# A change to a kernel

A Trainium2 kernel in raw Bass. Each change is traced through the code before it is run; then its result is given, and at the end why.

## The inputs

From the reference program:

~~~python
D_MODEL = 1024
BATCH = 1
SEQ = 256
DEPTH = 2
CTX_LEN = 256
GRID_W = 64
Q_BLOCK = 128
ROPE_THETA = 10000.0
EPS = 1e-6
MLA_HEADS = 6
MLA_Q_RANK = 256
MLA_KV_RANK = 128
MLA_NOPE = 64
MLA_ROPE = 32
MLA_V = 64
MLA_WIDTH = MLA_HEADS * MLA_V
GQA_HEADS = 6
GQA_KV_HEADS = 2
GQA_HEAD_DIM = 64
GQA_WIDTH = GQA_HEADS * GQA_HEAD_DIM
CONV_CH = 256
CONV_K = 31
MIX_WIDTH = MLA_WIDTH + GQA_WIDTH + CONV_CH
L_MLA_KV = 0
L_MLA_KR = L_MLA_KV + MLA_KV_RANK
L_GQA_K = L_MLA_KR + MLA_ROPE
L_GQA_V = L_GQA_K + GQA_KV_HEADS * GQA_HEAD_DIM
KV_COLS = L_GQA_V + GQA_KV_HEADS * GQA_HEAD_DIM
OFF_MLA_Q = 0
OFF_KV = OFF_MLA_Q + MLA_Q_RANK
OFF_GQA_Q = OFF_KV + KV_COLS
OFF_CONV = OFF_GQA_Q + GQA_WIDTH
OFF_GATE = OFF_CONV + 2 * CONV_CH
IN_COLS = OFF_GATE + MIX_WIDTH
N_MIXERS = 3
DA_HEADS = 8
DA_HEAD_DIM = 64
DA_V_DIM = 2 * DA_HEAD_DIM
ROPE_F = DA_HEAD_DIM // 4
FN_GROUPS = 8
FN_GROUP_DIM = D_MODEL // FN_GROUPS
HY_ORDER = 2
HY_EMB = 33
HY_BANDS = (HY_EMB - 1) // 2
def setup_inputs(seed=0):
    out = dict(first_inputs(seed))
    for name, value in second_inputs(seed + 1).items():
        if name != "x":
            out[name + "_2"] = value
    return out
def setup_inputs(seed=0):
    import zlib
    import numpy as np
    out = dict(_drawn_inputs(seed))
    spreads = {}
    factors = {'ctx': 3.001,
     'norm_w': 5.288,
     'b_mod': 4.539,
     'mla_q_norm': 7.526,
     'mla_kv_norm': 8.0,
     'gqa_q_norm': 8.0,
     'gqa_k_norm': 8.0,
     'conv_dw_b': 8.0,
     'conv_ln_w': 8.0,
     'conv_ln_b': 8.0,
     'conv_pw_b': 8.0,
     'norm1_g_2': 8.0,
     'norm2_g_2': 3.69,
     'attn_lq1_2': 5.543,
     'attn_lk1_2': 8.0,
     'attn_subln_g_2': 8.0,
     'fnet_b_o_2': 7.095,
     'final_g_2': 2.839}
    for name, (base, spread) in spreads.items():
        noise = np.random.default_rng([zlib.crc32(name.encode()), seed]).standard_normal(out[name].shape)
        drawn = base * np.exp(spread * noise) if base else spread * noise
        out[name] = __import__('jax').numpy.asarray(drawn.astype(out[name].dtype))
    for name, factor in factors.items():
        out[name] = (out[name] * factor).astype(out[name].dtype)
    return out
~~~

## The kernel

This version passes the check below. Parts that the changes do not touch are left out, as marked.

~~~python
from contextlib import ExitStack
import math
import numpy as np
import concourse.bass as bass
from concourse import mybir
F32 = mybir.dt.float32
F32R = mybir.dt.float32r
I32 = mybir.dt.int32
U32 = mybir.dt.uint32
ALU = mybir.AluOpType
ACT = mybir.ActivationFunctionType
AX_X = mybir.AxisListType.X
P = 128
D = 1024
KT = D // P
LAT = 256
TOK = 512
EPS = 1e-6
# ... lines 19 to 21 left out
QK = NOPE + ROPE
GQA_D = 64
# ... lines 24 to 30 left out
FF_TILES = D_FF // P
EXPERTS = 8
# ... lines 33 to 37 left out
RING = 4
# ... lines 39 to 42 left out
FF_CHUNKS = D_FF // 512
MODS2_FIRST, MODS3_FIRST = 6, 6
R_NORM, R_N1, R_N2, R_FB, R_FINAL, R_FINAL2, R_C, R_BMOD, R_ADA, R_ALL = 0, 2, 4, 6, 7, 8, 9, 13, 19, 31
# ... lines 46 to 52 stand in the diff
    t[:, T_ONES:T_ONES + P] = 1.0
    i = np.arange(P)
# ... lines 55 to 80 left out
    for h in range(2):
        t[:, T_DFTC + h * LAT:T_DFTC + (h + 1) * LAT] = norm * np.cos(b[h * P:(h + 1) * P])
        t[:, T_DFTS + h * LAT:T_DFTS + (h + 1) * LAT] = -norm * np.sin(b[h * P:(h + 1) * P])
    t[:, T_IOTA:T_IOTA + 256] = np.arange(256)
    t[:, T_UPPER:T_UPPER + P] = (i[:, None] < i[None, :])
    t[:, T_SEL] = i % 32 == 0
# ... lines 87 to 92 stand in the diff
    def __init__(self):
        self.g = 0
    def next(self):
        b, n = self.g % 8, self.g // 8
        self.g += 1
        return b, n
    def skip(self, n):
        self.g += n
# ... lines 101 to 127 left out
def build(nc, a, table, out, dumps=None):
    chunks = weight_chunks(a)
    index = {}
    for i, (name, _) in enumerate(chunks):
        index.setdefault(name, []).append(i)
    landed_at, total = [], [0] * RING
    for i, (_, parts) in enumerate(chunks):
# ... lines 135 to 137 left out
    with ExitStack() as ctx:
        def sb(name, shape, dt=F32):
            return ctx.enter_context(nc.sbuf_tensor(name, shape, dt))
        def sem(name):
            return ctx.enter_context(nc.semaphore(name))
        S_SCRATCH = 21400
        with ExitStack() as under:
            ring, H, modrow, scratch = [under.enter_context(nc.sbuf_tensor(name, shape, F32)) for name, shape in (
# ... lines 146 to 148 left out
        X = sb("X", [P, KT, TOK])
        tab = sb("tab", [P, T_ALL])
# ... lines 151 to 153 left out
        mod = [sb(f"mod{m}", [P, (24, 24, 48, 48)[m], 2]) for m in range(4)]
        cond = sb("cond", [P, 2, KT, 32])
        root = sb("root", [P, 4, 48])
        scale_col = sb("scale_col", [P, KT, 2])
        router = sb("router", [P, KT, EXPERTS])
# ... lines 159 to 210 left out
        HN_LO = H_r[:, :].rearrange("p (k t) -> p k t", k=KT)[:, :, 0:LAT]
        HN_HI = H_r[:, :].rearrange("p (k t) -> p k t", k=KT)[:, :, LAT:TOK]
# ... lines 213 to 245 left out
        bank = [ctx.enter_context(nc.psum_tensor(f"bank{b}", [P, 512], F32)) for b in range(8)]
# ... lines 247 to 252 left out
        bank_ready = [sem(f"bank_ready{b}") for b in range(8)]
        bank_taken = [sem(f"bank_taken{b}") for b in range(8)]
# ... lines 255 to 265 left out
        act_chain = sem("act_chain")
        dve_chain = sem("dve_chain")
# ... lines 268 to 273 stand in the diff
        h_ready = sem("h_ready")
        h_hi_ready = sem("h_hi_ready")
# ... lines 276 to 328 left out
        def norm_params(i):
            return [(TOK, 0, 1, 0, R_NORM), (TOK, 1, 1, 0, R_NORM + 1), (LAT, None, None, None, R_FINAL),
                    (TOK, 2, 1, 0, R_N1), (LAT, 2, 4, 3, R_N2), (LAT, 3, 1, 0, R_N1 + 1),
                    (LAT, 3, 4, 3, R_N2 + 1), (LAT, None, None, None, R_FINAL2)][i]
        def squares(i):
            if i == 5:
                return H[:, :, LAT:TOK]
            return view(10752 if i < 5 else 12288, KT, TOK)
        def layer_specs(l):
            nq = queries(l)
# ... lines 339 to 367 left out
        FF_HALVES = [(f"{w}.{c}", half) for c in range(FF_CHUNKS) for half in range(2) for w in ("w1", "w3")]
# ... lines 369 to 435 left out
        def _(sp):
# ... lines 437 to 463 left out
        def _(pool):
            chained = [0]
            def link(ins):
                chained[0] += 1
                ins.then_inc(pool_chain, 1)
                pool.wait_ge(pool_chain, chained[0])
# ... lines 470 to 472 left out
            for l in range(2):
# ... lines 474 to 476 left out
                product = H[:, 6, 0:queries(l)].rearrange("p (s t) -> p s t", s=ns)
# ... lines 478 to 492 left out
            with pool.Fori(0, passes) as j:
                for h in range(HALVES):
                    pool.wait_ge(hi_ready, j * HALVES + (SPLIT_BEFORE + h + 1))
                    own = slice(DVE_SHARE, HALF)
                    nc.gpsimd.tensor_tensor(low_half(h)[:, own], raw_half(h)[:, own],
                                            HI_PARTS[h % HI_RING][:, own].bitcast(F32), ALU.subtract).then_inc(lo_rest_ready, 1)
        @block.tensor
        def _(pe):
# ... lines 501 to 507 stand in the diff
                    m.then_inc(release.pop(0), 1)
                return m
            def split_product(out_, w, x_, first, last):
                product(out_, w[0], x_[0], first, False)
                product(out_, w[0], x_[1], False, False)
                return product(out_, w[1], x_[0], False, last)
            def start():
                b, n = t.next()
# ... lines 516 to 524 stand in the diff
                i = taken_chunks[0]
                assert chunks[i][0] == name, (chunks[i][0], name)
                taken_chunks[0] += 1
# ... lines 528 to 530 left out
            def transposes(parts):
                b, _ = start()
                for dst, src, n in parts(bank[b]):
                    m = nc.tensor.transpose(dst, src, ident[0:n, 0:n])
                m.then_inc(bank_ready[b], 1)
            def mod_first(m, c):
                s, w = chunk(f"mod{m}.{c}")
                b, _ = start()
# ... lines 539 to 542 left out
                last.then_inc(bank_ready[b], 1)
# ... lines 544 to 546 left out
            def mod_pair(what, mc):
# ... lines 548 to 552 left out
                else:
                    rb, rn = row_turn[mc]
                    b, _ = start()
                    pe.wait_ge(bank_taken[rb], rn + 1)
                    for j in range(4):
                        last = nc.tensor.matmul(bank[b][:, 2 * j:2 * j + 2], modrow[:, c % 2, P * j:P * j + P],
# ... lines 559 to 574 stand in the diff
                spread_roots([(None, 0, 1, norm_params(i)[0])])
            def spread_roots(specs):
                counts["roots"] += 1
                pe.wait_ge(root_ready, counts["roots"])
                for c0, (_, _, nb, n) in zip(spec_columns(specs)[0], specs):
                    b, _ = start()
# ... lines 581 to 586 left out
                    last.then_inc(bank_ready[b], 1)
            def sums_of_squares(specs):
                b, _ = start()
                for c0, (tiles, red, nb, n) in zip(spec_columns(specs)[0], specs):
                    for tt in range(n // P):
                        for k, sq in enumerate(tiles):
# ... lines 593 to 613 stand in the diff
                release.append(weights_used[s])
                s, w = chunk("in.kv", width=C_GQ - C_GK)
                columns(w, 0, P, hall)
                b, _ = start()
# ... lines 618 to 621 left out
                last.then_inc(bank_ready[b], 1)
# ... lines 623 to 678 left out
                for what, u in attention_steps((24, 12)[l], FILL[l]):
# ... lines 680 to 686 left out
                    if what == "scores":
                        for i in range(2):
                            b, _ = start()
# ... lines 690 to 697 left out
                            m.then_inc(bank_ready[b], 1)
                    else:
# ... lines 700 to 706 left out
                        if qt == 1:
                            b, _ = start()
# ... lines 709 to 721 left out
                            last.then_inc(bank_ready[b], 1)
# ... lines 723 to 765 left out
            norm(2)
            pe.wait_ge(ctx2_landed, 16)
# ... lines 768 to 780 stand in the diff
                if tt == 0:
                    s, w = chunk(f"qkv{4 + c}")
# ... lines 783 to 796 left out
            for what, u in attention_steps(2 * DA_HEADS, FILL[2]):
                if what.startswith("mod"):
                    mod_pair(what, u)
                elif what == "scores":
                    h, qt = u // 2, u % 2
                    for i in range(2):
                        b, _ = start()
                        r = slice(64 * i, 64 * i + 64)
                        product(bank[b][:, :], Q2[r, h, P * qt:P * qt + P], K2[r, h, :], True, True)\
                            .then_inc(bank_ready[b], 1)
                elif what == "values":
# ... lines 808 to 812 left out
                    if qt == 1:
                        b, _ = start()
# ... lines 815 to 817 left out
                        last.then_inc(bank_ready[b], 1)
# ... lines 819 to 824 left out
            for c in range(2):
                s, w = chunk(f"wo{c}")
                for j in range(4):
# ... lines 828 to 834 stand in the diff
                if name.startswith("w2"):
                    if name == "w2.0" and half == 0:
                        pe.wait_ge(hidden_lo_ready, FF_TILES)
                    if half == 0:
                        b, _ = start()
# ... lines 840 to 843 left out
                    if half:
                        last.then_inc(bank_ready[b], 1)
                else:
# ... lines 847 to 852 stand in the diff
                release.append(hi_used)
                if half:
# ... lines 855 to 865 stand in the diff
                last.then_inc(bank_ready[b], 1)
            for g in range(KT):
                pe.wait_ge(bank_taken[f_turns[g][0]], f_turns[g][1] + 1)
                group([(FG[:, g, tt, P * part:P * part + P],
# ... lines 870 to 874 left out
            for c in range(2):
                s, w = chunk(f"fo{c}")
                for j in range(4):
# ... lines 878 to 886 stand in the diff
            group([(ones, MASK[:, 0, :]), (upper, MASK[:, 1, :])], lambda bk: bk[:, 0:EXPERTS])
            group([(MASK[:, tt, :], tab[:, T_ONES:T_ONES + 1]) for tt in range(2)], lambda bk: bk[0:EXPERTS, 0:1])
# ... lines 889 to 892 left out
            b, _ = start()
            nc.tensor.matmul(bank[b][0:1, 0:OVER], tab[0:EXPERTS, T_PART:T_PART + 1], SELR[0:EXPERTS, :],
                             start=True, stop=True)
            nc.tensor.matmul(bank[b][0:1, 3:4], tab[0:EXPERTS, T_ONES:T_ONES + 1], OVR[0:EXPERTS, :],
                             start=True, stop=True).then_inc(bank_ready[b], 1)
# ... lines 898 to 921 left out
            with pe.Fori(0, passes) as j:
                halves = iter(half_chunks())
                def half_products(kind_, i_, parts, last):
                    h, _, kind, i, _ = next(halves)
# ... lines 926 to 1001 left out
        def _(act):
            t = Turns()
            chained = [0]
            counts = {"scaled": 0}
            def link(ins):
                chained[0] += 1
                ins.then_inc(act_chain, 1)
                act.wait_ge(act_chain, chained[0])
            act.dma_start(tab[:, :], table).then_inc(table_landed, 16)
            for dst, src in small_loads[::2]:
                act.dma_start(dst, src).then_inc(vectors_landed, 16)
            def take(func, dst, src, b, n, **kw):
                act.wait_ge(bank_ready[b], n + 1)
                nc.scalar.activation(dst, src, func, **kw).then_inc(bank_taken[b], 1)
            def copy_and_square(dst, dsq, src, b, n):
                act.wait_ge(bank_ready[b], n + 1)
                nc.scalar.activation(dst, src, ACT.Copy)
                nc.scalar.activation(dsq, src, ACT.Square).then_inc(bank_taken[b], 1)
            def mod_step(what, mc):
                b, n = t.next()
# ... lines 1022 to 1040 stand in the diff
                    norm_squares(i, written)
                rb, rn = t.next()
                if m is None:
                    return
                for k in range(KT):
                    if k < KT - 1:
                        counts["scaled"] += 1
                        act.wait_ge(scaled_ready, counts["scaled"])
                    else:
                        act.wait_ge(bank_taken[rb], rn + 1)
                    if i == 4:
                        nc.scalar.activation(HN_HI[:, k, :], H[:, k, 0:LAT], ACT.Identity,
                                             bias=mod[m][:, shift * KT + k, 0:1]).then_inc(h_hi_ready, 1)
                        continue
                    for s, t0, t1 in streams(n_tok):
                        last = nc.scalar.activation(H[:, k, t0:t1], H[:, k, t0:t1], ACT.Identity,
                                                    bias=mod[m][:, shift * KT + k, s:s + 1])
                    last.then_inc(h_ready, 1)
# ... lines 1059 to 1070 left out
            def layer1(l):
                nq = queries(l)
# ... lines 1073 to 1081 left out
                for j in range(3):
                    b, n = t.next()
                    copy_and_square(QG[:, j, 0:nq], SQ[:, 4 + j, 0:nq], bank[b][:, 0:nq], b, n)
                for c in range(2):
                    b, n = t.next()
                    if c:
# ... lines 1088 to 1094 stand in the diff
                        t.skip(6)
                    b, n = t.next()
                    take(ACT.Silu, GATE[:, j, 0:nq], bank[b][:, 0:nq], b, n)
# ... lines 1098 to 1112 left out
                def exps(u, turns):
                    _, _, _, keys = unit1(l, u)
                    act.wait_ge(max_ready, 24 * l + u + 1)
                    for i, (b, n) in enumerate(turns):
                        nc.scalar.activation(PR[:, u % 2, i, 0:keys], bank[b][:, 0:keys], ACT.Exp,
                                             scale=QK ** -0.5 if unit1(l, u)[0] < 3 else GQA_D ** -0.5,
                                             bias=nbias[:, u % 2, i:i + 1], accum_out=rsum[:, u % 2, i:i + 1])\
# ... lines 1120 to 1141 left out
                b, n = t.next()
                act.wait_ge(bank_taken[b], n + 1)
# ... lines 1144 to 1150 stand in the diff
                for c in range(2):
                    last = nc.scalar.activation(CONV[:, c, 0:nq], CONV[:, c, 0:nq], ACT.Silu,
                                                bias=svec[:, S_LNB + 2 * l + c:S_LNB + 2 * l + c + 1])
# ... lines 1154 to 1173 left out
            act.wait_ge(bank_ready[x[0][0]], x[0][1] + 1)
# ... lines 1175 to 1192 left out
            def exps2(u, turns):
                act.wait_ge(max_ready, 36 + u + 1)
                for i, (b, n) in enumerate(turns):
                    nc.scalar.activation(PR2[:, u % 2, i, :], bank[b][:, :], ACT.Exp, scale=GQA_D ** -0.5,
                                         bias=nbias[:, u % 2, i:i + 1], accum_out=rsum[:, u % 2, i:i + 1])\
                        .then_inc(bank_taken[b], 1)
            for what, u in attention_steps(2 * DA_HEADS, FILL[2]):
# ... lines 1200 to 1205 left out
                elif what == "values":
# ... lines 1207 to 1211 left out
                        ob, on = t.next()
                    if waiting:
# ... lines 1214 to 1220 stand in the diff
            for n in range(2):
                ff_split(n)
            norm(4, x)
            ff_split(2)
            used, ff_x = [], []
            for n, (name, half) in enumerate(FF_HALVES):
# ... lines 1227 to 1237 left out
                        hidden_high(n // 2)
                elif half:
# ... lines 1240 to 1245 stand in the diff
                if g % 2 == 0:
                    take(ACT.Copy, FG[:, g, :, :], bank[b][:, :].rearrange("p (t d) -> p t d", t=2), b, n)
# ... lines 1248 to 1254 left out
            nc.scalar.activation(EXD, DIF, ACT.Exp).then_inc(expdiff_ready, 1)
# ... lines 1256 to 1303 left out
        def _(dve):
# ... lines 1305 to 1307 left out
            counts = {"roots": 0, "rope": 0}
            mod_last = {}
            def link(ins):
                chained[0] += 1
                ins.then_inc(dve_chain, 1)
                dve.wait_ge(dve_chain, chained[0])
            def ready():
                b, n = t.next()
                dve.wait_ge(bank_ready[b], n + 1)
                return b, n
            def written(b, n):
                dve.wait_ge(bank_taken[b], n + 1)
            def bcast(x_, shape, axis):
                return x_.unsqueeze(axis).broadcast_to(shape)
            def mod_step(what, mc):
# ... lines 1323 to 1326 left out
                b, n = ready()
                part, k0 = c // 2, 4 * (c % 2)
                r = R_BMOD + 3 * m + part if m < 2 else R_ADA + 6 * (m - 2) + part
# ... lines 1330 to 1352 stand in the diff
                    written(*mod_last[m])
                    for s, _, _ in streams(n_tok):
                        last = v.scalar_tensor_tensor(scale_col[:, :, s], mod[m][:, KT * scale:KT * scale + KT, s], 1.0,
# ... lines 1356 to 1364 stand in the diff
                    for s, t0, t1 in streams(n_tok):
                        col = vec[:, k, r:r + 1] if m is None else scale_col[:, k, s:s + 1]
                        dst = X if i == 2 else H
# ... lines 1368 to 1370 left out
                        last.then_inc(bank_taken[rb], 1)
                    elif m is not None:
# ... lines 1373 to 1384 stand in the diff
                    b, n = ready()
                    if x_written:
                        written(*x_written[k])
                    for s, t0, t1 in streams(n_tok):
                        last = v.scalar_tensor_tensor(X[:, k, t0:t1], bank[b][:, t0:t1],
                                                      mod[m][:, KT * part + k, s:s + 1], X[:, k, t0:t1],
# ... lines 1391 to 1396 stand in the diff
                    dve.wait_ge(hi_ready, n + 1)
                    v.tensor_tensor(ff_half(n, ring_r), ff_half(n, ring), ff_high(n).bitcast(F32), ALU.subtract)\
# ... lines 1399 to 1405 left out
            def rotate(x_, rotated, c_, s_, tmp_, b):
                if counts["rope"]:
                    dve.wait_ge(rope_ready, counts["rope"])
                counts["rope"] += 1
                v.tensor_tensor(tmp_, rotated, s_, ALU.mult).then_inc(bank_taken[b], 1)
                link(v.tensor_tensor(x_, x_, c_, ALU.mult))
                return v.tensor_tensor(x_, x_, tmp_, ALU.add)
            def row_max(u, turns, keys, scale):
                for i, (b, n) in enumerate(turns):
                    dve.wait_ge(bank_ready[b], n + 1)
                    last = v.tensor_reduce(nmax[:, u % 2, i:i + 1], bank[b][:, 0:keys], AX_X, ALU.max, negate=True)
                link(last)
                v.tensor_scalar(nbias[:, u % 2, :], nmax[:, u % 2, :], scale, None, ALU.mult).then_inc(max_ready, 1)
            def layer1(l, x_written):
                nq = queries(l)
                ns = nq // LAT
                t.skip(9)
                for c in range(2):
# ... lines 1424 to 1428 left out
                    v.tensor_tensor(UP[:, c, 0:ns, PAD:PAD + LAT],
                                    bank[b][:, 0:nq].rearrange("p (s t) -> p s t", s=ns),
                                    SIG[:, 0:nq].rearrange("p (s t) -> p s t", s=ns), ALU.mult)\
# ... lines 1432 to 1439 stand in the diff
                    last = v.scalar_tensor_tensor(CQ[:, j, 0:nq], CQ[:, j, 0:nq],
                                                  svec[:, S_MQ + 2 * l + j:S_MQ + 2 * l + j + 1], bank[b][:, 0:nq],
                                                  ALU.mult, ALU.mult)
                last.then_inc(bank_taken[b], 1)
                for x_, r, w in [(CKV, S_MKV, TOK), (KG[:, 0, :], S_GK, TOK)] \
                        + [(QG[:, j, 0:nq], S_GQ, nq) for j in range(3)]:
                    b, n = ready()
                    v.scalar_tensor_tensor(x_, x_, svec[:, r + l:r + l + 1], bank[b][:, 0:w],
                                           ALU.mult, ALU.mult).then_inc(bank_taken[b], 1)
# ... lines 1449 to 1484 left out
                for what, u in attention_steps(units, FILL[l]):
# ... lines 1486 to 1500 left out
                    else:
# ... lines 1502 to 1506 left out
                        if qt == 1:
                            b, n = ready()
                            t0 = LAT * stream
                            v.tensor_tensor(H[:, pair, t0:t0 + LAT], bank[b][:, 0:LAT], GATE[:, pair, t0:t0 + LAT],
                                            ALU.mult).then_inc(bank_taken[b], 1)
# ... lines 1512 to 1519 left out
                for c in range(2):
                    last = v.scalar_tensor_tensor(CONV[:, c, 0:nq], bank[b][:, 0:nq], -1.0 / CONV_CH, CONV[:, c, 0:nq],
                                                  ALU.mult, ALU.add)
# ... lines 1523 to 1530 stand in the diff
                                                  svec[:, S_LNW + 2 * l + c:S_LNW + 2 * l + c + 1],
                                                  bank[rb][:, 0:nq], ALU.mult, ALU.mult)
                last.then_inc(bank_taken[rb], 1)
                for c in range(2):
                    b, n = ready()
# ... lines 1536 to 1542 stand in the diff
            v.tensor_tensor(lprod[:, :], lqk[:, 0:4:2], lqk[:, 1:4:2], ALU.mult).then_inc(lam_in, 1)
            b, n = ready()
# ... lines 1545 to 1551 left out
            link(v.tensor_scalar(subg[:, :], svec[:, S_SUB:S_SUB + 1], 1.0 - LAM_INIT, None, ALU.mult))
            x = []
            for k in range(KT):
# ... lines 1555 to 1561 stand in the diff
                    mod_step("mod second", (0, c - 1))
            mod_step("mod second", (0, 5))
            for l in range(2):
                norm(l, x)
                x = layer1(l, x)
            norm(2, x)
            x = []
            for k in range(KT):
# ... lines 1570 to 1575 stand in the diff
                for h in (2 * i, 2 * i + 1):
                    b, n = ready()
                    rotate((Q2 if h < DA_HEADS else K2)[:, h % DA_HEADS, 0:LAT], bank[b][:, 0:LAT], cos, sin,
# ... lines 1579 to 1589 left out
            for what, u in attention_steps(2 * DA_HEADS, FILL[2]):
# ... lines 1591 to 1595 left out
                elif what == "scale":
# ... lines 1597 to 1601 left out
                    link(v.tensor_scalar(PR2[:, s, 1, :], PR2[:, s, 1, :], rinv[:, s, 1:2], None, ALU.mult))
                    v.scalar_tensor_tensor(PR2[:, s, 0, :], PR2[:, s, 0, :], rinv[:, s, 0:1], PR2[:, s, 1, :],
                                           ALU.mult, ALU.add).then_inc(prob_ready, 1)
# ... lines 1605 to 1617 stand in the diff
            ff_low(2)
            ups = [n for n, (name, _) in enumerate(FF_HALVES) if not name.startswith("w2")]
# ... lines 1620 to 1630 left out
                        hidden_low(n // 2)
                ff_low(n + HI_RING)
            def down_lows(k):
# ... lines 1634 to 1640 stand in the diff
            link(v.tensor_tensor(scale_col[:, :, 1], mod[3][:, 2 * KT:3 * KT, 0], vec[:, :, R_FB], ALU.mult))
            for k in range(KT):
                last = v.tensor_scalar(X[:, k, 0:LAT], X[:, k, 0:LAT], scale_col[:, k, 1:2], None, ALU.add)
# ... lines 1644 to 1651 left out
            for g in range(KT):
                if g % 2:
                    b, n = ready()
# ... lines 1655 to 1661 stand in the diff
                b, n = ready()
                v.tensor_copy(LG[:, tt, :], bank[b][:, 0:EXPERTS]).then_inc(bank_taken[b], 1)
            written(b, n)
            v.max(MX[:, 0, :], LG[:, 0, :])
            link(v.max(MX[:, 1, :], LG[:, 1, :]))
            v.tensor_tensor(DIF, MX[:, :, 1], MX[:, :, 0], ALU.subtract).then_inc(diff_ready, 1)
# ... lines 1668 to 1674 left out
            v.tensor_tensor(MASK, OH1, OH2, ALU.add).then_inc(mask_ready, 1)
# ... lines 1676 to 1696 left out
            v.tensor_copy(RNK[0:EXPERTS, :], bank[b][0:EXPERTS, 0:1]).then_inc(bank_taken[b], 1)
            written(b, n)
            v.tensor_scalar(SELR[0:EXPERTS, :], iota[0:EXPERTS, 0:OVER], RNK[0:EXPERTS, :], OVR[0:EXPERTS, :],
                            ALU.is_equal, ALU.mult).then_inc(sel_ready, 1)
# ... lines 1701 to 1719 left out
            def tokens_low(turn):
                for half in range(2):
                    dve.wait_ge(tokens_hi_ready, turn * 2 + (half - 1))
                    ks = slice(4 * half, 4 * half + 4)
                    v.tensor_tensor(HE_LO[:, ks, :], bank[5 + half][:, :].rearrange("p (k s) -> p k s", k=4),
                                    HE[:, ks, :].bitcast(F32), ALU.subtract).then_inc(pass_taken[5 + half], 1)
            pick(0, 0)
            tokens_low(1)
            with dve.Fori(0, passes) as j:
                for what, i in moe_events():
                    if what == "split":
                        dve.wait_ge(hi_ready, j * HALVES + (SPLIT_BEFORE + i + 1))
                        own = slice(0, DVE_SHARE)
                        v.tensor_tensor(low_half(i)[:, own], raw_half(i)[:, own],
                                        HI_PARTS[i % HI_RING][:, own].bitcast(F32), ALU.subtract).then_inc(lo_ready, 1)
# ... lines 1735 to 1742 left out
                    elif what == "multiply":
                        dve.wait_ge(pass_ready[1], j * 7 + (i + 1))
                        dve.wait_ge(pass_taken[0], j * 7 + (i + 2))
                        v.tensor_tensor(HIDDEN, SIL, bank[1][:, :], ALU.mult).then_inc(pass_taken[1], 1)
                    elif what == "hidden":
                        dve.wait_ge(hidden_hi_ready, j * 7 + (FF_TILES + i + 1))
                        v.tensor_tensor(HT_LO[:, i % 2, :, :],
                                        bank[2][:, :].rearrange("p (k s) -> p k s", k=4),
                                        HT[:, i % 2, :, :].bitcast(F32), ALU.subtract).then_inc(pass_taken[2], 1)
# ... lines 1752 to 1793 left out
~~~

## The check

Each version is built for the chip and then run in the instruction-level simulator with its race detector on. The run must end, and the outputs must be finite and agree with the reference within bounds. A version can fail by a data race, a semaphore race, a deadlock, NaN or inf, wrong values, a read of memory that it has not written, or a refusal by the build. The simulator fills memory that was never written with NaN and refuses most reads of bytes that still belong to an earlier tile. The race detector takes semaphore waits and drains, with what follows from them, as order. Queue order serves between TensorE's matmuls and transposes, except in the row-tile case below; on another engine it does not order a compute instruction's write after an earlier compute instruction's read, whatever the distance. It also counts as data races, when nothing orders them, two engines on one PSUM bank and 32-partition quadrant, reads included; two matmuls from different row tiles of one tiling mode into one bank and quadrant; and two Pool instructions in which different Q7 cores both read or both write the same 16 partitions, the cores being counted from each operand's start partition. A wait on an engine's compute instruction covers its earlier compute instructions. Most reads of SBUF or PSUM bytes last written under another tensor's name are refused, padding included.

## Change 1, to the kernel above

~~~diff
--- before.py
+++ after.py
@@ -46,7 +46,7 @@
 S_MQ, S_MKV, S_GQ, S_GK, S_DWB, S_LNW, S_LNB, S_PWB, S_SUB, S_ALL = 0, 4, 6, 8, 10, 14, 18, 22, 26, 27
 T_ID, T_ONES, T_ROT, T_ROT32 = 0, 128, 256, 384
 T_COS, T_SIN, T_COS32, T_SIN32 = 416, 672, 928, 1184
-T_DFT, T_DFTC, T_DFTS, T_IOTA, T_UPPER, T_SEL, T_PART, T_RED, T_ALL = 1440, 1696, 2208, 2720, 2976, 3104, 3106, 3107, 3136
+T_DFT, T_DFTC, T_DFTS, T_IOTA, T_UPPER, T_SEL, T_PART, T_RED, T_EPS, T_ALL = 1440, 1696, 2208, 2720, 2976, 3104, 3106, 3107, 3112, 3136
 def constant_table():
     t = np.zeros((P, T_ALL), np.float32)
     t[:, T_ID:T_ID + P] = np.eye(P)
@@ -87,6 +87,7 @@
     t[:, T_SEL + 1] = i % 32 == 1
     t[:, T_PART] = i
     t[:, T_RED], t[:, T_RED + 1], t[:, T_RED + 2] = 1 / D, 1 / Q_RANK, 1 / P
+    t[:, T_EPS] = EPS
     t[:64, T_RED + 3] = t[64:, T_RED + 4] = 1 / GQA_D
     return t
 class Turns:
@@ -268,6 +269,7 @@
         pool_chain = sem("pool_chain")
         cond_ready = sem("cond_ready")
         squares_ready = sem("squares_ready")
+        sums_ready = sem("sums_ready")
         seed_ready = sem("seed_ready")
         root_ready = sem("root_ready")
         scaled_ready = sem("scaled_ready")
@@ -501,7 +503,7 @@
             t = Turns()
             taken_chunks = [0]
             release = []
-            counts = {"h": 0, "squares": 0, "roots": 0}
+            counts = {"h": 0, "sums": 0, "roots": 0}
             def product(out_, w, x_, first, last):
                 m = nc.tensor.matmul(out_, w, x_, start=first, stop=last)
                 if release and not last:
@@ -516,9 +518,11 @@
                 if n:
                     pe.wait_ge(bank_taken[b], n)
                 return b, n
-            def group(parts, out_of):
+            def group(parts, out_of, paced=None):
                 b, _ = start()
                 for i, (w, x_) in enumerate(parts):
+                    if paced is not None:
+                        pe.wait_ge(h_ready, paced + i + 1)
                     m = product(out_of(bank[b]), w, x_, i == 0, i == len(parts) - 1)
                 m.then_inc(bank_ready[b], 1)
             def chunk(name, k=KT, width=512, off=0):
@@ -559,16 +563,14 @@
                                                 tab[:, T_SEL:T_SEL + 2], start=True, stop=True)
                     last.then_inc(bank_ready[b], 1)
             def norm_sums(i):
-                n_tok, m = norm_params(i)[:2]
-                banks = [start()[0] for _ in range(n_tok // P)]
-                for k in range(KT):
-                    counts["squares"] += 1
-                    pe.wait_ge(squares_ready, counts["squares"])
-                    for tt, b in enumerate(banks):
-                        last = product(bank[b][:, 0:1], squares(i)[:, k, P * tt:P * tt + P],
-                                       tab[:, T_RED:T_RED + 1], k == 0, k == KT - 1)
-                        if k == KT - 1:
-                            last.then_inc(bank_ready[b], 1)
+                n_tok = norm_params(i)[0]
+                counts["sums"] += 1
+                pe.wait_ge(sums_ready, counts["sums"])
+                b, _ = start()
+                for tt in range(n_tok // P):
+                    last = product(bank[b][:, tt:tt + 1], squares(i)[:, KT - 1, P * tt:P * tt + P],
+                                   tab[:, T_RED:T_RED + 1], True, True)
+                last.then_inc(bank_ready[b], 1)
             def norm(i):
                 if i:
                     norm_sums(i)
@@ -593,21 +595,20 @@
                             last = product(bank[b][:, c0 + nb * tt:c0 + nb * tt + nb], sq[:, P * tt:P * tt + P],
                                            tab[:, T_RED + red:T_RED + red + nb], k == 0, k == len(tiles) - 1)
                 last.then_inc(bank_ready[b], 1)
-            def h_tiles():
+            def next_h():
                 counts["h"] += KT
-                pe.wait_ge(h_ready, counts["h"])
-            def columns(w, c0, width, rhs, out_of=None):
+                return counts["h"] - KT
+            def columns(w, c0, width, rhs, out_of=None, paced=None):
                 group([(w[:, k, c0:c0 + width], rhs(k)) for k in range(w.shape[1])],
-                      out_of or (lambda bk: bk[0:width, 0:rhs(0).shape[-1]]))
+                      out_of or (lambda bk: bk[0:width, 0:rhs(0).shape[-1]]), paced)
             def layer1(l):
                 nq = queries(l)
                 def hq(k):
                     return H[:, k, 0:nq]
                 def hall(k):
                     return H[:, k, :]
-                h_tiles()
                 s, w = chunk("in.q", width=C_GK)
-                columns(w, 0, P, hq)
+                columns(w, 0, P, hq, paced=next_h())
                 columns(w, P, P, hq)
                 columns(w, C_KV, P, hall)
                 columns(w, C_KR, ROPE, hall, lambda bk: bk[64:96, :])
@@ -768,13 +769,13 @@
             for k in range(KT):
                 transposes(lambda bk: [(bk[:, P * tt:P * tt + P], XIN2[:, tt, P * k:P * k + P], P) for tt in range(2)])
             norm(3)
-            h_tiles()
             q_turns = []
             for c in range(4):
                 s, w = chunk(f"qkv{c}")
                 for j in range(4):
                     q_turns.append((t.g % 8, t.g // 8))
-                    columns(w, P * j, P, (lambda k: H[:, k, 0:LAT]) if c < 2 else (lambda k: H[:, k, :]))
+                    columns(w, P * j, P, (lambda k: H[:, k, 0:LAT]) if c < 2 else (lambda k: H[:, k, :]),
+                            paced=None if c or j else next_h())
                 release.append(weights_used[s])
             for i in range(8):
                 c, tt = i // 4, i % 4
@@ -828,7 +829,7 @@
                     columns(w, P * j, P, lambda k: H[:, k, 0:LAT])
                 release.append(weights_used[s])
             norm(4)
-            h_tiles()
+            h4 = next_h()
             for n, (name, half) in enumerate(FF_HALVES):
                 pe.wait_ge(lo_ready, n + 1)
                 hi, lo = ff_high(n), ff_half(n, ring_r)
@@ -847,6 +848,8 @@
                     for j in range(2):
                         b, _ = start()
                         for k in range(KT):
+                            if n == 0 and j == 0:
+                                pe.wait_ge(h_ready, h4 + k + 1)
                             last = split_product(bank[b][:, 0:LAT], [x_[:, k, P * j:P * j + P] for x_ in (hi, lo)],
                                                  (HN_HI[:, k, :], HN_LO[:, k, :]), k == 0, k == KT - 1)
                         last.then_inc(bank_ready[b], 1)
@@ -855,11 +858,12 @@
                     release.append(weights_used[index[name][0] % RING])
             taken_chunks[0] += 2 * FF_CHUNKS + KT
             norm(5)
-            h_tiles()
+            h5 = next_h()
             f_turns = []
             for g in range(KT):
                 f_turns.append((t.g % 8, t.g // 8))
                 b, _ = start()
+                pe.wait_ge(h_ready, h5 + g + 1)
                 for tt in range(2):
                     last = product(bank[b][:, LAT * tt:LAT * tt + LAT], H[:, g, P * tt:P * tt + P],
                                    tab[:, T_DFT:T_DFT + 2 * P], True, True)
@@ -878,9 +882,10 @@
                     columns(w, P * j, P, lambda k: H[:, k, 0:LAT])
                 release.append(weights_used[s])
             norm(6)
-            h_tiles()
+            h6 = next_h()
             for tt in range(2):
-                group([(H[:, k, P * tt:P * tt + P], router[:, k, :]) for k in range(KT)], lambda bk: bk[:, 0:EXPERTS])
+                group([(H[:, k, P * tt:P * tt + P], router[:, k, :]) for k in range(KT)], lambda bk: bk[:, 0:EXPERTS],
+                      None if tt else h6)
             pe.wait_ge(mask_ready, 1)
             upper = tab[:, T_UPPER:T_UPPER + P]
             group([(upper, MASK[:, 0, :])], lambda bk: bk[:, 0:EXPERTS])
@@ -1022,19 +1027,19 @@
                 if what == "mod first":
                     take(ACT.Copy, modrow[:, mc[1] % 2, :], bank[b][:, :], b, n)
             def seed(columns):
-                b, n = (t.g - 1) % 8, (t.g - 1) // 8
-                act.wait_ge(bank_taken[b], n + 1)
-                link(nc.scalar.activation(root[:, 1, 0:columns], root[:, 0, 0:columns], ACT.Ln))
-                nc.scalar.activation(root[:, 1, 0:columns], root[:, 1, 0:columns], ACT.Exp, scale=-0.5)\
-                    .then_inc(seed_ready, 1)
+                b, n = t.next()
+                act.wait_ge(bank_ready[b], n + 1)
+                nc.scalar.activation(root[:, 1, 0:columns], bank[b][:, 0:columns], ACT.Abs_reciprocal_sqrt,
+                                     bias=tab[:, T_EPS:T_EPS + 1]).then_inc(seed_ready, 1)
+            def square(i, k, written):
+                n_tok = norm_params(i)[0]
+                if written:
+                    act.wait_ge(bank_taken[written[k][0]], written[k][1] + 1)
+                nc.scalar.activation(squares(i)[:, k, 0:n_tok], X[:, k, 0:n_tok], ACT.Square).then_inc(squares_ready, 1)
             def norm_squares(i, written):
-                n_tok = norm_params(i)[0]
-                for k in range(KT):
-                    if written:
-                        act.wait_ge(bank_taken[written[k][0]], written[k][1] + 1)
-                    nc.scalar.activation(squares(i)[:, k, 0:n_tok], X[:, k, 0:n_tok], ACT.Square).then_inc(squares_ready, 1)
-                t.skip(n_tok // P)
-                seed(n_tok // P)
+                for k in range(KT - 1 if i == 5 else 0, KT):
+                    square(i, k, written)
+                seed(norm_params(i)[0] // P)
             def norm(i, written):
                 n_tok, m, _, shift, _ = norm_params(i)
                 if i:
@@ -1088,7 +1093,6 @@
                         act.wait_ge(bank_taken[vb], vn + 1)
                     take(ACT.Sigmoid, SIG[:, 0:nq], bank[b][:, 0:nq], b, n)
                     vb, vn = t.next()
-                t.skip(1)
                 seed(spec_columns(layer_specs(l))[1])
                 for j in range(KT):
                     if j == 4:
@@ -1144,7 +1148,6 @@
                 for c in range(2):
                     last = nc.scalar.activation(PR[:, 0, c, 0:nq], CONV[:, c, 0:nq], ACT.Square)
                 last.then_inc(conv_sq, 1)
-                t.skip(1)
                 seed(spec_columns(conv_specs(l))[1])
                 t.skip(1)
                 act.wait_ge(bank_taken[(t.g - 1) % 8], (t.g - 1) // 8 + 1)
@@ -1214,7 +1217,6 @@
                         exps2(*waiting.pop())
                     if qt == 1:
                         copy_and_square(H[:, h, 0:LAT], Q2[:, h, 0:LAT], bank[ob][:, 0:LAT], ob, on)
-            t.skip(1)
             seed(spec_columns(DA_SPECS)[1])
             t.skip(DA_HEADS)
             x = x_tiles()
@@ -1240,6 +1242,8 @@
                     ff_x.append(t.next())
                 if n + HI_RING < len(FF_HALVES):
                     ff_split(n + HI_RING)
+                if name.startswith("w2") and half and len(ff_x) > 1:
+                    square(5, len(ff_x) - 2, ff_x)
             norm(5, ff_x)
             for g in range(KT):
                 b, n = t.next()
@@ -1330,23 +1334,26 @@
                 v.tensor_tensor(mod[m][:, 4 * c:4 * c + 4, :], bank[b][:, 0:8].rearrange("p (k s) -> p k s", k=4),
                                 bcast(vec[:, k0:k0 + 4, r], [P, 4, 2], 2), ALU.add).then_inc(bank_taken[b], 1)
                 mod_last[m] = (b, n)
-            def squares_in(columns, per_bank):
-                for c in range(0, columns, per_bank):
-                    b, n = ready()
-                    v.tensor_scalar(root[:, 0, c:c + per_bank], bank[b][:, 0:per_bank], EPS, None, ALU.add)\
-                        .then_inc(bank_taken[b], 1)
-                written(b, n)
-            def newton(columns):
-                m, y, p_, r = (root[:, i, 0:columns] for i in range(4))
+            def roots(columns):
+                y, p_, r = (root[:, i, 0:columns] for i in range(1, 4))
+                b, n = ready()
                 counts["roots"] += 1
                 dve.wait_ge(seed_ready, counts["roots"])
-                link(v.tensor_tensor(p_, y, y, ALU.mult))
-                link(v.tensor_tensor(p_, p_, m, ALU.mult))
-                link(v.tensor_scalar(p_, p_, -0.5, 1.5, ALU.mult, ALU.add))
-                v.tensor_tensor(r, y, p_, ALU.mult).then_inc(root_ready, 1)
-            def norm_roots(i):
-                squares_in(norm_params(i)[0] // P, 1)
-                newton(norm_params(i)[0] // P)
+                link(v.scalar_tensor_tensor(p_, y, -0.5, y, ALU.mult, ALU.mult))
+                v.scalar_tensor_tensor(p_, bank[b][:, 0:columns], EPS, p_, ALU.add, ALU.mult).then_inc(bank_taken[b], 1)
+                written(b, n)
+                v.scalar_tensor_tensor(r, p_, 1.5, y, ALU.add, ALU.mult).then_inc(root_ready, 1)
+            def add_squares(i, k):
+                if k < 1:
+                    return
+                n_tok = norm_params(i)[0]
+                dve.wait_ge(squares_ready, KT * i + k + 1)
+                total = v.tensor_tensor(squares(i)[:, k, 0:n_tok], squares(i)[:, k, 0:n_tok],
+                                        squares(i)[:, k - 1, 0:n_tok], ALU.add)
+                if k < KT - 1:
+                    link(total)
+                else:
+                    total.then_inc(sums_ready, 1)
             def norm(i, x_written):
                 n_tok, m, scale, _, r = norm_params(i)
                 if m is not None:
@@ -1356,9 +1363,15 @@
                                                       vec[:, :, r], ALU.add, ALU.mult)
                     link(last)
                 if i:
-                    norm_roots(i)
+                    for k in range(KT - 1 if i < 7 else 0, KT):
+                        add_squares(i, k)
+                    roots(n_tok // P)
                 rb, _ = ready()
                 rs = bank[rb]
+                def low_h(k):
+                    dve.wait_ge(h_hi_ready, k + 1)
+                    v.scalar_tensor_tensor(HN_LO[:, k, :], H[:, k, 0:LAT], mod[m][:, 3 * KT + k, 0:1],
+                                           HN_HI[:, k, :].bitcast(F32), ALU.add, ALU.subtract).then_inc(h_ready, 1)
                 for k in range(KT):
                     if x_written:
                         written(*x_written[k])
@@ -1373,12 +1386,11 @@
                         last.then_inc(scaled_ready, 1)
                     elif i == 7:
                         last.then_inc(final_scaled, 1)
+                    if i == 4 and k:
+                        low_h(k - 1)
                 if i == 4:
-                    for k in range(KT):
-                        dve.wait_ge(h_hi_ready, k + 1)
-                        v.scalar_tensor_tensor(HN_LO[:, k, :], H[:, k, 0:LAT], mod[m][:, 3 * KT + k, 0:1],
-                                               HN_HI[:, k, :].bitcast(F32), ALU.add, ALU.subtract).then_inc(h_ready, 1)
-            def residual(m, part, n_tok, x_written, before=lambda k: None):
+                    low_h(KT - 1)
+            def residual(m, part, n_tok, x_written, next_norm, before=lambda k: None):
                 turns = []
                 for k in range(KT):
                     before(k)
@@ -1391,6 +1403,7 @@
                                                       ALU.mult, ALU.add)
                     last.then_inc(bank_taken[b], 1)
                     turns.append((b, n))
+                    add_squares(next_norm, k - 1)
                 return turns
             def ff_low(n):
                 if n < len(FF_HALVES):
@@ -1432,8 +1445,7 @@
                         .then_inc(bank_taken[b], 1)
                 glu = (b, n)
                 columns = spec_columns(layer_specs(l))[1]
-                squares_in(columns, columns)
-                newton(columns)
+                roots(columns)
                 t.skip(4)
                 b, n = ready()
                 for j in range(2):
@@ -1523,8 +1535,7 @@
                 last.then_inc(bank_taken[b], 1)
                 written(b, n)
                 columns = spec_columns(conv_specs(l))[1]
-                squares_in(columns, columns)
-                newton(columns)
+                roots(columns)
                 rb, _ = ready()
                 for c in range(2):
                     last = v.scalar_tensor_tensor(CONV[:, c, 0:nq], CONV[:, c, 0:nq],
@@ -1536,7 +1547,7 @@
                     v.scalar_tensor_tensor(H[:, 6 + c, 0:nq], bank[b][:, 0:nq],
                                            svec[:, S_PWB + 2 * l + c:S_PWB + 2 * l + c + 1], GATE[:, 6 + c, 0:nq],
                                            ALU.add, ALU.mult).then_inc(bank_taken[b], 1)
-                return residual(l, 2, nq, x_written)
+                return residual(l, 2, nq, x_written, l + 1)
             v.memset(cond[:, :, :, :], 0.0).then_inc(cleared, 1)
             dve.wait_ge(vectors_landed, VECTORS_IN)
             dve.wait_ge(vectors2_landed, VECTORS2_IN)
@@ -1555,7 +1566,9 @@
                 b, n = ready()
                 v.tensor_copy(X[:, k, :], bank[b][:, :]).then_inc(bank_taken[b], 1)
                 x.append((b, n))
-            norm_roots(0)
+                add_squares(0, k - 1)
+            add_squares(0, KT - 1)
+            roots(TOK // P)
             for c in range(6):
                 mod_step("mod first", (0, c))
                 if c:
@@ -1570,6 +1583,7 @@
                 b, n = ready()
                 v.tensor_copy(X[:, k, LAT:TOK], bank[b][:, 0:LAT]).then_inc(bank_taken[b], 1)
                 x.append((b, n))
+                add_squares(3, k - 1)
             norm(3, x)
             t.skip(2 * DA_HEADS)
             for i in range(8):
@@ -1605,13 +1619,12 @@
                 else:
                     t.skip(1 + u % 2)
             columns = spec_columns(DA_SPECS)[1]
-            squares_in(columns, columns)
-            newton(columns)
+            roots(columns)
             for h in range(DA_HEADS):
                 b, n = ready()
                 v.scalar_tensor_tensor(H[:, h, 0:LAT], H[:, h, 0:LAT], subg[:, 0:1], bank[b][:, 0:LAT],
                                        ALU.mult, ALU.mult).then_inc(bank_taken[b], 1)
-            x = residual(2, 2, LAT, x)
+            x = residual(2, 2, LAT, x, 4)
             for n in range(2):
                 ff_low(n)
             norm(4, x)
@@ -1634,7 +1647,7 @@
                 if k:
                     ff_low(len(ups) + 2 * k + HI_RING - 1)
                 ff_low(len(ups) + 2 * k + HI_RING)
-            x = residual(2, 5, LAT, x, before=down_lows)
+            x = residual(2, 5, LAT, x, 5, before=down_lows)
             for s in range(RING, MOE_RING):
                 dve.sem_inc(weights_used[s], 1)
             norm(5, x)
@@ -1655,7 +1668,7 @@
                     v.tensor_copy(H[:, g, 0:LAT], bank[b][:, 0:LAT]).then_inc(bank_taken[b], 1)
                 else:
                     t.skip(1)
-            x = residual(3, 2, LAT, None)
+            x = residual(3, 2, LAT, None, 6)
             norm(6, x)
             iota = tab[:, T_IOTA:T_IOTA + 256]
             for tt in range(2):
~~~

### Trace

1. Hunks in order.
 - Table: adds column `T_EPS`=3112 inside `T_ALL`=3136, filled with `EPS`.
 - Semaphores: adds `sums_ready`.
 - TensorE: `group` and `columns` gain `paced`. `norm_sums` takes one bank and one matmul per 128 tokens, on `squares(i)[:, KT-1]`. `h_tiles` becomes `next_h`, used in layer1, qkv, norms 4, 5 and 6.
 - ScalarE: `seed` takes a turn, reads PSUM and applies `Abs_reciprocal_sqrt`. `square` is split out, and norm 5's tiles 0..6 move into the feed-forward loop. Three `t.skip(1)` go.
 - VectorE: `squares_in`/`newton` become `roots`. `add_squares` chains the tile sums. `low_h` is interleaved in norm 4. `residual` gains `next_norm`. The x loops for norms 0 and 3 add squares.

2. Table. `T_RED`=3107 uses offsets 0..4, so 3107..3111, and 3112 is free. ScalarE reads it in `seed` after `act.wait_ge(bank_ready[b], n + 1)`. That increment comes from a matmul that itself reads `tab`, so the DMA landing is ordered before it, provided TensorE waits for the table before its own reads (that wait is not printed).

3. Turns. TensorE's `norm_sums` does one `start()`. ScalarE's `seed` does one `t.next()`, replacing `t.skip(n_tok // P)`. VectorE's `roots` does one `ready()`. For layer, conv and DA specs there was one bank: ScalarE skipped 1 and seeded, and now only seeds. VectorE had one `ready()` in `squares_in` and has one now. Norm 0 uses `roots(TOK // P)` once and `norm` skips roots for i=0. The three counts agree.

4. Does the bank phase matter? Norms 0, 1 and 3 lose three turns each and norms 2, 4, 5 and 6 lose one each, so the MoE part starts 13 turns earlier. The MoE code has fixed banks such as `bank[5 + half]`, and its handover from turns is left out. This stays a residual risk. The printed turns all compute `g % 8`.

5. Root arithmetic. y is about (m+eps)^-1/2. `p_ = y * -0.5 * y`, then `p_ = (bank + EPS) * p_`, then `r = (p_ + 1.5) * y`. This equals y(1.5 - 0.5(m+eps)y²), the old Newton step. The PSUM operand is one of two inputs and the other is SBUF, which the Trainium skill's PSUM page allows. The first op is linked. The second increments `bank_taken`, and `written(b, n)` waits for it before `p_` is read. All operands start at partition 0.

6. Is the seed accurate and allowed? The Trainium skill's ScalarE page names accuracy trouble for `Rsqrt` and `Reciprocal` and does not speak of `Abs_reciprocal_sqrt`. A relative error e in y becomes about 1.5e² after the step, so a 1e-3 seed is harmless. Whether the builder has the name cannot be settled from the printed lines.

7. Two engines on the sums bank. ScalarE reads it, then increments `seed_ready`. VectorE's first read of the bank follows `dve.wait_ge(seed_ready, counts["roots"])`. TensorE's reuse waits `bank_taken`, which only VectorE increments, after that wait. No collision.

8. `root[:, 1]` rewrite by ScalarE. The old `bank_taken` wait is gone. The earlier VectorE read of y is the op incrementing `root_ready`. TensorE waits that in `spread_roots` before the next sums, and ScalarE waits the `bank_ready` of those. Ordered. VectorE's rewrite of `p_` and r follows `ready()` on the same bank, so it is ordered after its old reads and TensorE's old reads of `root[:, 3]`.

9. Matmuls in `norm_sums`: outputs `bank[b][:, tt:tt + 1]`, tt=0..3 or 0..1, each start and stop. Each clear touches bits, not data, so finished columns survive. Columns 0:n_tok/128 are all written before the seed reads them.

10. `add_squares`, norm 1: in `residual`, k=0 gives -1 and k=1 gives 0, both returning. k=2 gives tile 1, waiting `squares_ready` ≥ 8+2=10, and s1+=s0, linked. k=7 gives tile 6, waiting 15. `norm(1)` gives tile 7, waiting 16, and increments `sums_ready`. TensorE waits 2, norm 0 having made 1. Norm 0 goes through the x loop plus an explicit tile 7. Norm 7 takes all of 0..7 in `norm`, waits 58..64. Each norm has eight ScalarE increments in order. Tile 7 holds the full sum.

11. Could the residual wait starve ScalarE? Square k-1 waits the `bank_taken` of x[k-1], issued in VectorE's previous iteration. So it runs if ScalarE has reached the norm. Before norm 4 stand `ff_split(0)` and `ff_split(1)`. They need weight halves and high buffers; their body is left out. The first-half chunks `w1.0`, `w3.0` fit beside `wo0`, `wo1` in a ring of 4, so landing does not need the residual.

12. Norm 5 is the tightest cycle. With L=len(ups), VectorE at k=3 runs `down_lows`, needing split L+6+HI_RING, which ScalarE issues at w2.3 half 0. Before that, ScalarE does square(5,1), needing only residual 1, which is done. After residual 3 VectorE waits square(5,2). At w2.3 half 1 `len(ff_x)`=4, so `square(5, 2, ...)` is issued there, after split L+7+HI_RING. That split needs TensorE finished with half L+7 and at the first product of half L+8, which carries the `hi_used` increment; VectorE has already made both low halves. At k=7, len 8 gives square 6, and `norm_squares` does tile 7. First trip: len 2 gives tile 0. The cycle closes.

13. Norm 5's early write goes to `H[:, k, LAT:TOK]`, the bytes of `HN_HI`. Its readers are the w1/w3 products and `low_h`. All ups precede w2, and ScalarE's wait on a residual bank, itself fed by later matmuls, covers them. The name H is used by the writer and by the readers of the squares alike.

14. Norm 4 `low_h(k-1)`: VectorE writes H[k-1] and `scaled_ready`; ScalarE writes HN_HI[k-1] and `h_hi_ready`; VectorE waits k, then overwrites HN_LO[k-1] in place. For the last tile ScalarE waits `bank_taken[rb]`, incremented before `low_h(7)`. No cycle.

15. Pacing. Does `h4 + k + 1` name the right tile? `h_ready` gets one increment per tile; the ones of norm 4 are VectorE's, the others ScalarE's, and a norm starts only after the previous one's are consumed. n=0, j=0 waits for all eight, so later groups are covered. Norm 5's g loop waits h5+1..h5+8. At g=7 its bank is the root bank, already taken before tile 7's `h_ready`. Qkv, layer1 and norm 6 pace only their first group, whose eight parts cover all tiles.

16. X overwrites: norm 2 writes X in place, and `add_squares(2, 7)` has waited for all ScalarE reads. The bias add on X after norm 5 is likewise behind `squares_ready` 48.

17. Weighing: no printed line fails. The riskiest new access is ScalarE's early square into `H[:, k, LAT:TOK]`, closed by its `bank_taken` wait on `written[k]`. What remains is the unseen MoE bank handover, `ff_split`, and the activation name. The forecast is a pass.

Verdict before the run: it passes the check (chance of passing: 82 in 100).

### Result

The version passed the check. It also gave the right result on a Trainium2 chip.

## Why change 1 passed

A near version deadlocked:

~~~text
DeadlockException: Deadlock detected!
simulate(): machine quiescent with 7 timeline(s) still parked — deadlock:
  Core 0: PE waits for DVE, DVE waits for ACT, ACT waits for PE.
  The program has branches, so an instruction said to be still to come may never run.
  Core 0: PE is stuck at I-5648 (EventSemaphore, just before kernel.py:508): lo_ready (Sem181) is 36 and must be >= 37. DVE I-10592 (TensorTensor, kernel.py:1407) would add 1, but comes 2 instructions after I-10589, where DVE is stuck; 49 more instructions would add to it.
[cut]
~~~

From that version to this one:

~~~diff
--- before.py
+++ after.py
@@ -1032,11 +1032,13 @@
                 nc.scalar.activation(root[:, 1, 0:columns], bank[b][:, 0:columns], ACT.Abs_reciprocal_sqrt,
                                      bias=tab[:, T_EPS:T_EPS + 1]).then_inc(seed_ready, 1)
+            def square(i, k, written):
+                n_tok = norm_params(i)[0]
+                if written:
+                    act.wait_ge(bank_taken[written[k][0]], written[k][1] + 1)
+                nc.scalar.activation(squares(i)[:, k, 0:n_tok], X[:, k, 0:n_tok], ACT.Square).then_inc(squares_ready, 1)
             def norm_squares(i, written):
-                n_tok = norm_params(i)[0]
-                for k in range(KT):
-                    if written:
-                        act.wait_ge(bank_taken[written[k][0]], written[k][1] + 1)
-                    nc.scalar.activation(squares(i)[:, k, 0:n_tok], X[:, k, 0:n_tok], ACT.Square).then_inc(squares_ready, 1)
-                seed(n_tok // P)
+                for k in range(KT - 1 if i == 5 else 0, KT):
+                    square(i, k, written)
+                seed(norm_params(i)[0] // P)
             def norm(i, written):
                 n_tok, m, _, shift, _ = norm_params(i)
@@ -1241,4 +1243,6 @@
                 if n + HI_RING < len(FF_HALVES):
                     ff_split(n + HI_RING)
+                if name.startswith("w2") and half and len(ff_x) > 1:
+                    square(5, len(ff_x) - 2, ff_x)
             norm(5, ff_x)
             for g in range(KT):
~~~

The dangerous place is norm 5's sum chain, which sits inside the last feed-forward residual. After each tile, VectorE runs `add_squares(next_norm, k - 1)`, which blocks on `squares_ready`. Only later does `before(k)`, here `down_lows`, make the low halves that TensorE's w2 products need.

ScalarE's squares must therefore be queued among its remaining splits. The line `if name.startswith("w2") and half and len(ff_x) > 1: square(5, len(ff_x) - 2, ff_x)` does that. Tile k-1 is queued once w2.k's second half has been handled, and `norm_squares` keeps only tile 7.

The near version queued all eight squares in `norm(5, ff_x)`, behind every `ff_split`. Its message fits. TensorE needs `lo_ready` 37 and has 36. VectorE's `TensorTensor` that would add 1 comes 2 instructions after the point where VectorE is stuck, likely the `squares_ready` wait of `add_squares(5, 1)` after tile 2. ScalarE waits for TensorE, likely at a later split, so it never reaches the squares.

The rule comes from the code's waits and the message: each engine takes its queue in order, so a producer placed behind work that depends on its consumer closes a cycle.

The trace in hindsight. Step 12 decided it: it names norm 5 as "the tightest cycle" and places `square(5, 2, ...)` at w2.3 half 1, before VectorE's next `down_lows`. Recounting `len(ff_x) - 2` gives tile 0 at length 2, tile 2 at length 4 and tile 6 at length 8, as written. The waits 10, 15, 16, 58..64 and 48, and the 13 lost turns, also recount correctly.

Steps 2, 4, 6, 11 and 12 leaned on left-out lines: the table wait, the MoE bank handover, the activation name and the body of `ff_split`. The simulator pass settles these for the checker, and the correct chip run shows that the seed and the new bank phase work there.

To carry over. When a wait on another engine is moved inside a loop that also feeds a third engine, check for each trip that the awaited instruction stands in its engine's queue before anything that needs the loop's later trips.
